# A change to a kernel

A Trainium2 kernel in Tile for eight cores. Each change is traced through the code before it is run; then its result is given, and at the end why.

## The inputs

From the reference program:

~~~python
D_MODEL = 1024
BATCH = 1
SEQ = 128
DEPTH = 1
DEC_BATCH = 1
DEC_SEQ = 512
PAST_LEN = 128
GRID_W = 64
N_FOUR_GROUPS = 4
FOUR_GROUP = 128
FOUR_W = N_FOUR_GROUPS * FOUR_GROUP
N_HEADS = 4
HEAD_K = 128
HEAD_V = 128
HGRN_K_W = N_HEADS * HEAD_K
HGRN_V_W = N_HEADS * HEAD_V
D_FF = 2816
CHUNK = 32
N_MOD = 9
EPS = 1e-6
IN_COLS = FOUR_W + 3 * HGRN_K_W + 2 * HGRN_V_W + 2 * D_MODEL
kernel_name = "hybrid_fnet_hgrn2_macaron_diffusion_step"
_drawn_inputs = setup_float32
def setup_float32(seed: int = 0) -> dict:
    key = jax.random.key(0)
    ks = jax.random.split(key, 17)
    n = jax.random.normal
    f32 = jnp.float32
    return {
        "x_prompt": n(ks[0], (BATCH, SEQ, D_MODEL), f32),
        "x_sample": n(ks[1], (DEC_BATCH, DEC_SEQ, D_MODEL), f32),
        "state_hgrn": 0.5 * n(ks[2], (DEC_BATCH, DEPTH, 2, N_HEADS, HEAD_K, HEAD_V), f32),
        "c": n(ks[3], (DEC_BATCH, D_MODEL), f32),
        "c_ctx": n(ks[4], (D_MODEL,), f32),
        "w_mod": 0.5 * D_MODEL ** -0.5 * n(ks[5], (DEPTH, D_MODEL, N_MOD * D_MODEL), f32),
        "b_mod": 0.01 * n(ks[6], (DEPTH, N_MOD * D_MODEL), f32),
        "norm_pre": 1.0 + 0.05 * n(ks[7], (DEPTH, 3, D_MODEL), f32),
        "norm_post": 1.0 + 0.05 * n(ks[8], (DEPTH, 3, D_MODEL), f32),
        "ffn_w_in": D_MODEL ** -0.5 * n(ks[9], (DEPTH, 2, D_MODEL, 2 * D_FF), f32),
        "ffn_w_out": D_FF ** -0.5 * n(ks[10], (DEPTH, 2, D_FF, D_MODEL), f32),
        "w_in": D_MODEL ** -0.5 * n(ks[11], (DEPTH, D_MODEL, IN_COLS), f32),
        "w_four": FOUR_W ** -0.5 * n(ks[12], (DEPTH, FOUR_W, D_MODEL), f32),
        "hgrn_gain": 1.0 + 0.05 * n(ks[13], (DEPTH, HGRN_V_W), f32),
        "w_hgrn": HGRN_V_W ** -0.5 * n(ks[14], (DEPTH, HGRN_V_W, D_MODEL), f32),
        "w_out": D_MODEL ** -0.5 * n(ks[15], (DEPTH, D_MODEL, D_MODEL), f32),
        "lb_logits": 0.5 * n(ks[16], (DEPTH + 1, 2, HGRN_K_W), f32),
    }
def setup_float32(seed=0):
    import zlib
    import numpy as np
    out = dict(_drawn_inputs(seed))
    spreads = {}
    factors = {'state_hgrn': 8.0, 'norm_post': 3.451, 'hgrn_gain': 6.248}
    for name, (base, spread) in spreads.items():
        noise = np.random.default_rng([zlib.crc32(name.encode()), seed]).standard_normal(out[name].shape)
        drawn = base * np.exp(spread * noise) if base else spread * noise
        out[name] = __import__('jax').numpy.asarray(drawn.astype(out[name].dtype))
    for name, factor in factors.items():
        out[name] = (out[name] * factor).astype(out[name].dtype)
    return out
def setup_inputs():
    return {k: jnp.asarray(v).astype(jnp.bfloat16) for k, v in setup_float32(0).items()}
~~~

## The kernel

This version passes the check below. Parts that the changes do not touch are left out, as marked.

~~~python
import numpy as np
import concourse.bass as bass
from concourse import mybir
AF = mybir.ActivationFunctionType
ALU = mybir.AluOpType
BF = mybir.dt.bfloat16
F32 = mybir.dt.float32
I32 = mybir.dt.int32
GROUPS = [list(range(8))]
D = 1024
KT = 8
FF = 352
HT = [(0, 128), (128, 128), (256, 96)]
EPS = 1e-6
LEVELS = (64, 32, 16)
RC, RR, RQ = -2.502279370065361, 1.2635614835234765, (-0.8379350324279482, 0.6923508244933989)
SHARE = {
    "W1": "W0", "hT30": "hT10", "hT31": "hT11", "Wm": "W0", "wo2": "wmB",
    "rcv0_01": "rcv0", "rcv1_01": "rcv1", "rcv0_11": "rcv2", "rcv1_11": "rcv3",
    "rcv0_02": "rcv0", "rcv1_02": "rcv1", "rcv0_12": "rcv2", "rcv1_12": "rcv3", "ya0": "wmB", "ya1": "W0",
    "th": "x00", "lf": "x01", "cc_": "x10", "ct": "x11", "dg0": "x02", "dg1": "x12", "gsnd": "snd0", "eq": "hT10", "ek": "hT11",
    "Dl0": "junk", "Dl1": "junk2", "Dl2": "xo", "ma0": "G1", "mb0": "A2", "ma1": "B2", "sall": "wq", "yr": "k2", "orc": "kf",
    "wmA": "am", "yo0": "xo", "yo1": "wz", "b30x": "b10x", "b31x": "b11x", "osnd": "Eq", "ysnd": "uT",
}
BLK = (0, 1, 3, 4)
def input_shard_spec():
    allax = ("core_a", "core_b", "hbm")
    return {
        "ffn_w_out": (None, None, allax, None),
        "state_hgrn": (None, None, "hbm", ("core_a", "core_b"), None, None),
        "lb_logits": (None, "hbm", ("core_a", "core_b")),
    }
def _tables():
# ... lines 34 to 43 left out
    for h in range(2):
        half = slice(64 * h, 64 * h + 64)
        ch[h, :, 64 * h:64 * h + 64] = cp[:, half] / 16
        ch[h, :, 128 + 64 * h:192 + 64 * h] = -sp[:, half] / 16
    masks = np.zeros((2, 128, 4, 128))
    s, t = np.meshgrid(np.arange(128), np.arange(128), indexing="ij")
    for li, L in enumerate(LEVELS):
        same = (s // (2 * L)) == (t // (2 * L))
# ... lines 52 to 60 left out
BLK = (0, 1, 3, 4)
class Plan:
    def __init__(self):
        self.ev, self.tasks, self.pe, self.dve, self.act, self.n = {}, [], 0.0, 0.0, 0.0, 0
        self.fill = None
    def spawn(self, gen, bias=0.0, at=0.0):
        self.n += 1
        t = {"g": gen, "ready": at, "bias": bias, "n": self.n, "want": None}
        self.tasks.append(t)
        self._next(t)
    def _next(self, t):
        try:
            w = next(t["g"])
            t["want"] = w if isinstance(w, str) else tuple(w) + (0, 0, 0, True, 0)[len(w):]
        except StopIteration:
            self.tasks.remove(t)
    def done(self, name, lat=0.0):
        self.ev[name] = self.now + lat
    def run(self):
        while self.tasks:
# ... lines 81 to 103 left out
            else:
                pe, lat, dve, wait, act = w
                end = st
                if pe:
# ... lines 108 to 115 left out
                if dve:
                    self.dve = max(self.dve, t0 if wait else st) + dve
                    if wait:
                        end = max(end, self.dve)
                t["ready"] = end + lat
            self.now = t["ready"]
            self._next(t)
def kernel(tc, ins, outs):
    with tc.manual_schedule():
        _kernel(tc, ins, outs)
def _kernel(tc, ins, outs):
# ... lines 127 to 139 left out
    V, A_, P_, T_ = nc.vector, nc.scalar, nc.gpsimd, nc.tensor
    plan = Plan()
# ... lines 142 to 144 left out
    with pool as sb, psb as pb, psd as pd:
        cnt = [0]
        def S(shape, dt=BF, name=None, tag=None, bufs=None):
            cnt[0] += 1
            nm = name or f"t{cnt[0]}"
            kw = {}
            if bufs is not None:
                kw["bufs"] = bufs
            return sb.tile(shape, dt, name=nm, tag=tag or SHARE.get(nm, nm), **kw)
        def big(dt=F32):
            cnt[0] += 1
            return pb.tile([128, 512 if dt == F32 else 1024], dt, name=f"big{cnt[0]}", tag="big")
        def mm(o, l, r, st, sp):
            T_.matmul(o, lhsT=l, rhs=r, start=st, stop=sp)
        def flat(t):
            return t[:].rearrange("p a b -> p (a b)")
        cspecs, copen, K = [], {}, {}
        def coll(name, shapes):
            cspecs.append((name, shapes))
        def cadvance():
            if not cspecs:
                copen.clear()
                return
            name, shapes = cspecs.pop(0)
            tiles = [S(sh, dt, nm) for sh, dt, nm in shapes]
            cm = tc.collective(replica_groups=GROUPS, shared_outs=[t[:] for t in tiles], sems=len(tiles))
            cc = cm.__enter__()
            copen.update(name=name, cm=cm, cc=cc, tiles=tiles, i=0, w=0, inc=[])
        def csend(name, src, pat, gather, wait=True):
            assert copen["name"] == name, (copen["name"], name)
            i, cc, tl = copen["i"], copen["cc"], copen["tiles"]
            kw = {"repeat" if gather else "rearrange": pat}
            inc = cc.remote_dma_broadcast_einops(tl[i][:], src, remote_sem=cc.sems[i], **kw)
            copen["inc"].append(inc)
            copen["i"] += 1
            if wait:
                cwait(name)
            return tl[i]
        def cwait(name):
            assert copen["name"] == name, (copen["name"], name)
            w, cc, tl = copen["w"], copen["cc"], copen["tiles"]
            cc.wait_inc(cc.sems[w], copen["inc"][w], acquire=[tl[w][:]])
            copen["w"] += 1
            if copen["w"] == len(tl):
                copen["cm"].__exit__(None, None, None)
                cadvance()
        coll("mA", [([128, 8, 4], F32, "mAe")])
        coll("mB", [([128, 8, 14], F32, "mBe")])
        for b in range(2):
            f_ = [([128, 8, 4, 40], BF, f"rcv{i}_{b}1") for i in range(2)]
            if b == 0:
                coll("f10", f_)
            else:
                coll("h20f11", [([128, 8, KT, 40], BF, "hT20")] + f_)
                coll("h21", [([128, 8, KT, 40], BF, "hT21")])
        coll("gab", [([128, 8, 2, 80], BF, "grc")])
        coll("y", [([128, 8, 80], BF, "yr")])
        coll("o", [([128, 8, 80], BF, "orc")])
        for b in range(2):
            coll(f"h3{b}", [([128, 8, KT, 40], BF, f"hT3{b}")])
        for b in range(2):
            coll(f"f2{b}", [([128, 8, 4, 40], BF, f"rcv{i}_{b}2") for i in range(2)])
            if b == 0:
                coll("kv", [([128, 8, 128], BF, "sall")])
        for b in range(2):
            coll(f"out{b}", [([40, 8, D], BF, f"ya{b}")])
        cadvance()
        onesd = S([128, 128], BF, "onesd")
        V.memset(onesd[:], 0.5 / D)
        warm = pd.tile([128, 512], F32, name="warm", tag="warm")
        def fill(n):
            for _ in range(n):
                mm(warm[:, 0:128], onesd[:], onesd[:], True, True)
        plan.fill = fill
        ld = nc.sync.dma_start
        ld2 = nc.scalar.dma_start
        rowsB = S([16, 128], BF, "rowsB")
        ident = S([128, 128], BF, "ident")
        rowsA = S([126, 128], BF, "rowsA")
        wmA = S([128, KT, 256], BF, "wmA")
# ... lines 225 to 243 left out
        def load_ffn(i, split, mid=lambda: None):
            src = ins["ffn_w_in"][0, i].rearrange("(k p) c -> p k c", p=128)
            W = K.pop("W2t") if i else S([128, 2 * KT * FF + 3 * D], BF, f"W{i}")
            wg = W[:, 0:KT * FF].rearrange("p (k c) -> p k c", k=KT)
            wu = W[:, KT * FF:2 * KT * FF].rearrange("p (k c) -> p k c", k=KT)
            wo = W[:, 2 * KT * FF:].rearrange("p (t c) -> p t c", t=3)
            n = KT // split
            def inp(j):
                ld(wg[:, n * j:n * j + n, :], src[:, n * j:n * j + n, bass.ds(pid * FF, FF)])
                ld(wu[:, n * j:n * j + n, :], src[:, n * j:n * j + n, bass.ds(pid * FF + 2816, FF)])
            inp(0)
            def rest():
                for j in range(1, split):
                    inp(j)
                mid()
                ld(wo[:, 0:2, :], ins["ffn_w_out"][0, i, 0:256, :].rearrange("(t p) c -> p t c", p=128))
                ld(wo[0:96, 2, :], ins["ffn_w_out"][0, i, 256:352, :])
            return (wg, wu, wo), rest
        def mid():
            for t in range(3):
                ld(xs[1, t][0][:], xs[1, t][1])
        W1, w1rest = load_ffn(0, 2, mid)
        def gate(t):
            P_.memset(t[0:1, 0, 0:1], 0.0)
# ... lines 268 to 289 left out
        def newton(u, n, nm, rows=128):
            y, a, h = (S([rows, n], F32, nm + c) for c in "yah")
            V.tensor_scalar(y[:].bitcast(I32), u.bitcast(I32), -0.5, float(0x5F3759DF - 0x400000), ALU.mult, ALU.add)
            V.tensor_tensor(a[:], y[:], y[:], op=ALU.mult)
            V.tensor_tensor(a[:], a[:], u, op=ALU.mult)
            V.scalar_tensor_tensor(out=h[:], in0=a[:], scalar=RQ[0], in1=a[:], op0=ALU.add, op1=ALU.mult)
            V.scalar_tensor_tensor(out=y[:], in0=a[:], scalar=RR, in1=y[:], op0=ALU.subtract, op1=ALU.mult)
            V.scalar_tensor_tensor(out=y[:], in0=h[:], scalar=RQ[1], in1=y[:], op0=ALU.add, op1=ALU.mult)
            return y
# ... lines 299 to 304 left out
        def mods(p, w, i):
            for k in range(KT):
                mm(p[:, 2 * i:2 * i + 2], w[:, k, 128 * i:128 * i + 128], cond[:, k, :], k == 0, k == KT - 1)
        def mods_send(p, nt, nm):
            own = S([128, nt * 2], F32, nm + "o")
            V.tensor_copy(own[:], p[:, 0:2 * nt])
            return csend(nm, own[:], "R p f -> S p R f", True)
        def mods2(ev, nt, base, nm):
            md = S([128, 8 * nt, 2], F32, nm + "m")
            V.tensor_tensor(md[:], ev[:].rearrange("p r (i t) -> p (r i) t", t=2),
                            prm[:, base:base + 8 * nt].unsqueeze(2).to_broadcast([128, 8 * nt, 2]), op=ALU.add)
            return md
        junk = S([128, D], BF, "junk")
        junk2 = S([128, D], BF, "junk2")
        def sumsq(b, t):
            x_, n = xs[b, t][0], 128 if t < 2 else 64
            if t == 1:
                V.scalar_tensor_tensor(out=junk2[0:n, :], in0=x_[:], scalar=1.0, in1=x_[:], op0=ALU.mult,
                                       op1=ALU.mult, accum_out=ssb[b][0:n, t:t + 1])
            else:
                A_.activation(junk[0:n, :], x_[:], AF.Square, accum_out=ssb[b][0:n, t:t + 1])
        def scale_x(b):
            u = S([128, 3], F32, f"su{b}")
            V.tensor_scalar(u[:], ssb[b][:], 0.5 / D, 0.5 * EPS, ALU.mult, ALU.add)
            r = newton(u[:], 3, f"rn{b}")
            for t in range(3):
                x_, n = xs[b, t][0], 128 if t < 2 else 64
                V.tensor_scalar(x_[:], x_[:], r[0:n, t:t + 1], RC, ALU.mult, ALU.mult)
# ... lines 333 to 340 left out
        xo = S([80, D], BF, "xo")
# ... lines 342 to 350 left out
        wz, wq, wv, wu_ = (S([128, KT, 128], BF, n_) for n_ in ("wz", "wq", "wv", "wu_"))
# ... lines 352 to 370 left out
        KORD = ((0, 0), (1, 0), (0, 1), (1, 1), (0, 2), (1, 2), (2, 0), (2, 1))
        def x_transposes(b, ks, pt, t):
            x_, n = xs[b, t][0], 128 if t < 2 else 64
            for j, k in enumerate(ks):
                T_.transpose(pt[:, 320 * j + 128 * t:320 * j + 128 * t + n], x_[:, 128 * k:128 * k + 128], ident[0:n, 0:n])
        def x_evac(b, k, pt, j):
            h = hT1[b]
            for ty, o, i_ in ((1, h[:, k, :, 0:32], pt[:, 320 * j:320 * j + 256].rearrange("p (a b) -> p a b", a=8)),
                              (0, h[:, k, :, 32:40], pt[:, 320 * j + 256:320 * j + 320].rearrange("p (a b) -> p a b", a=8))):
                if k not in K3[1]:
                    V.tensor_scalar(o, i_, a1[:, k, ty:ty + 1], sh1[:, k, ty:ty + 1], ALU.mult, ALU.add)
                else:
                    A_.activation(o, i_, AF.Identity, scale=a1[:, k, ty:ty + 1], bias=sh1[:, k, ty:ty + 1])
        fill(12)
        pts = [big(BF) for _ in K3]
        for t in range(3):
            for ks_, pt in zip(K3, pts):
# ... lines 388 to 390 left out
        def pre_coef(sc, i, nm):
            a = S([128, KT, 2], F32, nm)
            V.scalar_tensor_tensor(out=a[:], in0=sc, scalar=1.0,
                                   in1=prm[:, 72 + 8 * i:80 + 8 * i].unsqueeze(2).to_broadcast([128, KT, 2]),
                                   op0=ALU.add, op1=ALU.mult)
            return a
        a1 = pre_coef(sc1, 0, "a1")
        def h1cols(b):
            return lambda k: hT1[b][:, k, :, :].rearrange("p a b -> p (a b)")
        def f11_send(i, snd):
            pat = "R p S a f -> S p R a f"
            if i == 0:
                yield "h2s0"
                rcvs["f1", 1, 0] = csend("h20f11", snd[:], pat, False, wait=False)
                plan.done("f110s")
                yield "h20"
                cwait("h20f11")
                plan.done("f110", 3.4)
                plan.done("f110w")
            else:
                yield "f110w"
                yield (0, 1.0)
                rcvs["f1", 1, 1] = csend("h20f11", snd[:], pat, False)
                plan.done("f111", 2.4)
                gate(wu_)
                Wm = S([128, 2 * KT * FF + 3 * D], BF, "Wm")
                K["wlg"] = Wm[:, 0:4096].rearrange("p (k c) -> p k c", k=KT)
                K["ttok"] = [Wm[:, 4096 + 2048 * i:6144 + 2048 * i].rearrange("p (t c) -> p t c", t=2) for i in range(2)]
                ld(wu_[:], wi[:, :, bass.ds(head * 128, 128)])
                ld(wgab[:], wi[:, :, bass.ds(pid * 256 + 3072, 256)])
                ld(tch[:], d_ch[bass.ds(dr, 1), :, :].rearrange("a p c -> p (a c)"))
                ld(ttokp[:], d_tokp[:, :])
        def ffn_task(nm, b, mv, W, first=None, wait=None):
            wg, wu, wo = W
            hid, pend = [], []
            if wait:
                yield wait
            def flush():
                while pend:
                    pend.pop(0)()
            def silu(pg, m):
                sg = S([128, 320], BF, tag="sg", bufs=2)
                A_.activation(sg[0:m, :], pg[0:m, 0:320], AF.Silu)
                return sg
            def gate_up(pu, sg, t, m):
                hd = S([128, 320], BF, tag=f"hid{t}", bufs=2)
                V.tensor_tensor(hd[0:m, :], pu[0:m, 0:320], sg[0:m, :], op=ALU.mult)
                hid.append(hd)
# ... lines 439 to 487 left out
        def add_pieces(nm, b, p, i):
            r_ = rcvs[nm, b, i]
            for R in range(8):
                mm(p[:, 0:160], ident[:], r_[:, R, :, :].rearrange("p a f -> p (a f)"), R == 0, R == 7)
        def meansq(sq, n, w, on):
            pn = big()
            mm(pn[:, 0:w], eps1[:], one1[0:1, 0:w], True, False)
            mm(pn[:, 0:w], eps2[:], one1[0:1, 0:w], False, False)
            for k in range(n):
                mm(pn[:, 0:w], on[:], sq[:, k, :] if n > 1 else sq, False, k == n - 1)
            return pn
        def residual(p_fn, parts, x, G, nm, out, sq_done=lambda: None):
            sq = S([128, KT, 40], BF, tag="sq", bufs=2)
            mg = S([128, KT, 40], F32, tag="mg", bufs=2)
# ... lines 502 to 543 left out
        def mod(m):
            return K["mB"][:, 8 * (m - 2):8 * (m - 1), :]
        def expand(c, nm):
            e = S([128, KT, 40], F32, nm)
            P_.tensor_copy(e[:, :, 0:32], c[:, :, 1:2].to_broadcast([128, KT, 32]))
            P_.tensor_copy(e[:, :, 32:40], c[:, :, 0:1].to_broadcast([128, KT, 8]))
            K[nm] = e
        def post_coef(g, i, f, nm):
            a = S([128, KT, 2], F32, nm)
            V.scalar_tensor_tensor(out=a[:], in0=g, scalar=f,
                                   in1=prm[:, 96 + 8 * i:104 + 8 * i].unsqueeze(2).to_broadcast([128, KT, 2]),
                                   op0=ALU.mult, op1=ALU.mult)
            return a
        dd, omd, sgn, nsgn, ndd = (dirt[:, i:i + 1] for i in range(5))
# ... lines 558 to 562 left out
        def second_x_task():
            yield (0, 3.3)
            for n_, ks_ in enumerate(K3):
                yield (0.55, 0)
                pt = big(BF)
                for t in range(3):
                    x_transposes(1, ks_, pt, t)
                yield (0, 0.1)
                for j, k in enumerate(ks_):
                    yield (0, 0, 0 if n_ == 1 else 0.54, False)
                    x_evac(1, k, pt, j)
            plan.done("h1B", 1.0)
# ... lines 575 to 611 left out
        x1, h2, hT2 = [None, None], [None, None], [None, None]
        def pieces_fn(nm, b):
            def f(p, i):
                yield f"{nm}{b}{i}"
                yield (0.65, 0.2)
                add_pieces(nm, b, p, i)
            return f
        def bound1(b):
            o = [None]
            yield f"f1{b}1"
            yield "mB"
            yield from residual(pieces_fn("f1", b), 2, xT[:, :, 40 * b:40 * b + 40], K["G1"], f"b1{b}", o,
                                lambda: plan.done(f"b1{b}s"))
            x1[b] = o[0]
            yield from prenorm(x1[b], K["A2"], K["B2"], f"b1{b}p", o)
            h2[b] = o[0]
            yield (0, 0)
            pat = "R p a f -> S p R a f"
            if b == 0:
                hT2[b] = csend("h20f11", h2[b][:], pat, True, wait=False)
                plan.done("h2s0")
                sent = plan.now
                yield "f110s"
                cwait("h20f11")
                plan.ev["h20"] = sent + 2.8
            else:
                hT2[b] = csend("h21", h2[b][:], pat, True)
                plan.done("h21", 3.0)
            yield (0, 0.2)
            if b == 1:
                gate(K["wlg"])
                ld(K["wlg"], wi[:, :, 2560:3072])
                for i in range(2):
                    ld(K["ttok"][i], d_tok[256 * i:256 * i + 256, :].rearrange("(t p) c -> p t c", p=128))
                ld(wh[:], ins["w_hgrn"][0].rearrange("(k p) c -> p k c", p=128))
                for i in range(4):
                    ld(wo2[:, 2 * i:2 * i + 2, :], ins["w_out"][0].rearrange("(k p) c -> p k c", p=128)[:, 2 * i:2 * i + 2, :])
        th = S([128, 640], F32, "th")
        lf = S([128, 640], F32, "lf")
        qs = S([128, 640], BF, "qs")
        tq = S([128, 640], BF, "tq")
        ks = S([128, 640], BF, "ks")
        vT = S([128, 640], BF, "vT")
        uT = S([128, 640], BF, "uT")
        cc_ = S([128, 640], F32, "cc_")
        ct = S([128, 640], F32, "ct")
        vv = S([128, 640], BF, "vv")
        gsnd = S([128, 8, 2, 80], BF, "gsnd")
        def proj(w, b, out, act):
            p = big()
            out.append(p)
            h = hT2[b]
            s0, p0 = (0, 256) if b == 0 else (64, 0)
            yield (0.53, 0)
            for k in range(KT):
                if k == 4:
                    yield (0.8, 0, 0, True, act)
                mm(p[:, s0:s0 + 256], w[:, k, :], h[:, :, k, 0:32], k == 0, k == KT - 1)
            for k in range(KT):
                mm(p[:, p0:p0 + 64], w[:, k, :], h[:, :, k, 32:40], k == 0, k == KT - 1)
        def qs_task(b, p):
            yield (0, 0.6)
            yield (0, 0, 0.4)
            c = slice(320 * b, 320 * b + 320)
            V.scalar_tensor_tensor(out=qs[:, c], in0=tq[:, c], scalar=1.0, in1=p[:, 0:320], op0=ALU.add, op1=ALU.mult)
            plan.done(f"qs{b}")
        def ln_task(b):
            c = slice(320 * b, 320 * b + 320)
            if b == 0:
                yield "b11s"
            else:
                yield (0, 0.5)
            yield (0, 0.1, 0, True, 1.85)
            A_.activation(lf[:, c], th[:, c], AF.Ln, scale=hl[:, 0:1], bias=hl[:, 1:2])
            plan.done(f"lf{b}")
            plan.act += 1.28
        def inproj_task(b):
            yield f"h2{b}"
            c = slice(320 * b, 320 * b + 320)
            o = []
            yield from proj(wz, b, o, 0.32)
            A_.activation(th[:, c], o[-1][:, 0:320], AF.Tanh, scale=0.5)
            (V if b == 0 else P_).tensor_scalar(ks[:, c], th[:, c], hl[:, 2:3], hl[:, 0:1], ALU.mult, ALU.add)
            if b == 0:
                plan.dve += 0.36
            plan.spawn(ln_task(b), bias=1.0, at=plan.now)
            yield from proj(wq, b, o, 0.32)
            A_.activation(tq[:, c], o[-1][:, 0:320], AF.Tanh, scale=0.5)
            plan.spawn(qs_task(b, o[-1]), bias=0.5, at=plan.now)
            yield from proj(wv, b, o, 0.32)
            A_.copy(vT[:, c], o[-1][:, 0:320])
            plan.done(f"v{b}", 0.5)
            plan.done(f"vp{b}")
        def extra_task(b):
            yield f"vp{b}"
            c = slice(320 * b, 320 * b + 320)
            o = []
            yield from proj(wu_, b, o, 0.32)
            A_.copy(uT[:, c], o[-1][:, 0:320])
            plan.done(f"u{b}", 0.5)
            for i in range(2):
                yield (0.65, 0)
                p = big()
                for k in range(KT):
                    if k == 4:
                        yield (0.65, 0, 0, True, 0.32)
                    mm(p[:, 0:320], wgab[:, k, 128 * i:128 * i + 128], hT2[b][:, :, k, :], k == 0, k == KT - 1)
                tg = S([128, 320], F32, tag="tgab", bufs=2)
                A_.activation(tg[:], p[:, 0:320], AF.Tanh, scale=0.5)
                P_.tensor_scalar(gsnd[:, :, i, 40 * b:40 * b + 40], tg[:].rearrange("p (a b) -> p a b", a=8), 0.5, 0.5, ALU.mult, ALU.add)
            if b == 1:
                yield (0, 1.0)
                K["grc"] = csend("gab", gsnd[:], "R p S a f -> S p R a f", False)
                plan.done("gab", 2.5)
        def blk(t, b, lo=0, hi=640):
            return t[:, lo:hi].rearrange("p (n b) -> p n b", b=b)
        dce = S([128, 5], F32, "dce")
        dcm = S([128, 5], F32, "dcm")
        Eq = S([128, 640], BF, "Eq")
        Ek = S([128, 640], BF, "Ek")
        q2 = S([128, 640], BF, "q2")
        k2 = S([128, 640], BF, "k2")
        kf = S([128, 640], BF, "kf")
        kb = S([128, 640], BF, "kb")
        Aa = S([128, 4, 640], BF, "am")
        eq = S([128, 640], F32, "eq")
        ek = S([128, 640], F32, "ek")
        dec = S([128, 5], F32, "dec")
        GR = ((0, 256), (256, 640))
        def hgrn_task(g):
            lo, hi = GR[g]
            w = hi - lo
            nb = w // 128
            b0 = lo // 128
            c = slice(lo, hi)
            def bk(t, b):
                return t[:, 0:w].rearrange("p (n b) -> p n b", b=b)
            f = w / 256
            sub_eng = P_ if g == 1 else V
            yield f"lf{g}"
            yield (0, 0.1, 0.58 * f)
            V.tensor_tensor_scan(cc_[:, c], amask[:, c], lf[:, c], 0.0, ALU.mult, ALU.add)
            yield (0, 0.1, 0.4 * f)
            V.scalar_tensor_tensor(out=ct[:, c], in0=lf[:, c], scalar=ndd, in1=cc_[:, c], op0=ALU.mult, op1=ALU.add)
            Dl, El = [None] * 4, [None] * 4
            def level_sub(li):
                Dl[li] = S([128, 384], F32, tag=SHARE.get(f"Dl{li}", f"Dl{li}"))
                if li < 3:
                    L = LEVELS[li]
                    ref = blk(cc_, 2 * L, lo, hi)[:, :, L - 1:L].to_broadcast([128, w // (2 * L), 2 * L])
                    eng = sub_eng if li < 2 else V
                    eng.tensor_tensor(bk(Dl[li], 2 * L), blk(ct, 2 * L, lo, hi), ref, op=ALU.subtract)
                else:
                    ref = blk(cc_, 16, lo, hi)[:, :, 7:8].to_broadcast([128, w // 16, 16])
                    V.tensor_tensor(bk(Dl[li], 16), blk(ct, 16, lo, hi), ref, op=ALU.subtract)
                    V.tensor_scalar(Dl[li][:, 0:w], Dl[li][:, 0:w], 40.0, -40.0, ALU.min, ALU.max)
            def level_exp(li):
                E = S([128, 384], BF, tag="El", bufs=2)
                E2 = E
                if li < 3:
                    L = LEVELS[li]
                    A_.activation(bk(E, 2 * L)[:, :, 0:L], bk(Dl[li], 2 * L)[:, :, 0:L], AF.Exp, scale=-1.0)
                    A_.activation(bk(E, 2 * L)[:, :, L:], bk(Dl[li], 2 * L)[:, :, L:], AF.Exp)
                else:
                    A_.activation(E[:, 0:w], Dl[li][:, 0:w], AF.Exp, scale=sgn)
                    E2 = S([128, 384], BF, "El2")
                    A_.activation(E2[:, 0:w], Dl[li][:, 0:w], AF.Exp, scale=nsgn)
                El[li] = (E, E2)
            def level_mul(li):
                E, E2 = El[li]
                X = S([128, 384], BF, tag="Xl", bufs=2)
                Y = S([128, 384], BF, tag="Yl", bufs=2)
                V.tensor_tensor(X[:, 0:w], qs[:, c], E[:, 0:w], op=ALU.mult)
                V.tensor_tensor(Y[:, 0:w], ks[:, c], E2[:, 0:w], op=ALU.mult)
                return X, Y
            def level_mm(li, X, Y):
                pa = big()
                for n in range(nb):
                    mm(pa[:, 128 * n:128 * n + 128], Y[:, 128 * n:128 * n + 128], X[:, 128 * n:128 * n + 128], True, True)
                return pa
            def level_mask(li, pa):
                V.tensor_tensor(blk(Aa[:, li, :], 128, lo, hi), pa[:, 0:w].rearrange("p (n b) -> p n b", b=128),
                                maskt[:, li:li + 1, :].to_broadcast([128, nb, 128]), op=ALU.mult)
            if g == 1:
                level_sub(0)
                level_sub(1)
            yield (0, 0.1, 0.2 + 0.75 * f)
            nbb = lambda t: blk(t, 128, lo, hi)
            V.tensor_scalar(dce[:, b0:b0 + nb], nbb(cc_)[:, :, 127], dd, None, ALU.mult)
            V.tensor_scalar(dcm[:, b0:b0 + nb], nbb(cc_)[:, :, 127], omd, None, ALU.mult)
            V.scalar_tensor_tensor(out=nbb(eq), in0=nbb(ct), scalar=sgn,
                                   in1=dce[:, b0:b0 + nb].unsqueeze(2).to_broadcast([128, nb, 128]), op0=ALU.mult, op1=ALU.add)
            V.scalar_tensor_tensor(out=nbb(ek), in0=nbb(ct), scalar=nsgn,
                                   in1=dcm[:, b0:b0 + nb].unsqueeze(2).to_broadcast([128, nb, 128]), op0=ALU.mult, op1=ALU.add)
            yield (0, 0, 0, True, 0.1 + 0.6 * f)
            A_.activation(dec[:, b0:b0 + nb], nbb(cc_)[:, :, 127], AF.Exp)
            A_.activation(Ek[:, c], ek[:, c], AF.Exp)
            A_.activation(Eq[:, c], eq[:, c], AF.Exp)
            exp_done = plan.now
            if g == 0:
                for li in (0, 1):
                    yield (0, 0, 0.34 * f, False)
                    level_sub(li)
            yield (0, 0, 0.34 * f, False)
            level_sub(2)
            yield (0, 0, 0.6 * f, False)
            level_sub(3)
            yield (0, 0, 0, True, 0.4 * f)
            level_exp(0)
            yield f"qs{g}"
            yield f"v{g}"
            yield (0.2, 0, 0, True, 0.25 * f)
            pvt = big(BF)
            for n in range(nb):
                T_.transpose(pvt[:, 128 * n:128 * n + 128], vT[:, lo + 128 * n:lo + 128 * n + 128], ident[:])
            A_.copy(vv[:, c], pvt[:, 0:w])
            yield (0, 0.1, 0.42 * f)
            V.tensor_tensor(k2[:, c], ks[:, c], Ek[:, c], op=ALU.mult)
            V.tensor_tensor(q2[:, c], qs[:, c], Eq[:, c], op=ALU.mult)
            yield (0.2, 0.1)
            pk = big(BF)
            for n in range(nb):
                T_.transpose(pk[:, 128 * n:128 * n + 128], k2[:, lo + 128 * n:lo + 128 * n + 128], ident[:])
            yield (0, 0, 0, True, 1.1 * f)
            level_exp(1)
            A_.activation(kf[:, c], pk[:, 0:w], AF.Copy, scale=omd)
            A_.activation(kb[:, c], pk[:, 0:w], AF.Copy, scale=dd)
            if g == 1:
                V.tensor_copy(kf[:, 256:384], pk[:, 0:128])
            plan.done(f"kf{g}", 0.9)
            yield (0, 0.1, 0.42 * f)
            xy = level_mul(0)
            yield (0.2 * f, 0.2)
            pa = level_mm(0, *xy)
            for li in (1, 2, 3):
                yield (0, 0.1, 0.42 * f)
                xy = level_mul(li)
                if li < 3:
                    level_exp(li + 1)
                    plan.act += 0.4 * f
                yield (0, 0.0, 0.36 * f)
                level_mask(li - 1, pa)
# ... lines 854 to 858 left out
        def cols(t, n):
            return t[:, 128 * BLK[n]:128 * BLK[n] + 128]
        gg = {}
        def g_task(b):
            yield "v1"
            yield (0.9, 0)
            p = big()
            for i in range(4):
                for k in range(KT):
                    mm(p[:, 40 * i:40 * i + 40], K["wlg"][:, k, 128 * i:128 * i + 128], h2[b][:, k, :], k == 0, k == KT - 1)
            g_ = S([128, 160], F32, f"gg{b}")
            tg = S([128, 160], F32, f"tg{b}")
            A_.activation(tg[:], p[:, 0:160], AF.Tanh, scale=0.5)
            yield (0, 0.4)
            V.scalar_tensor_tensor(out=g_[:], in0=tg[:], scalar=1.0, in1=p[:, 0:160], op0=ALU.add, op1=ALU.mult)
            P_.tensor_tensor(g_[:].rearrange("p (a b) -> p a b", a=4), g_[:].rearrange("p (a b) -> p a b", a=4),
                             hgain[:].unsqueeze(2).to_broadcast([128, 4, 40]), op=ALU.mult)
            gg[b] = g_
        def state_task():
            yield "kf0"
            yield "kf1"
            yield (0.5, 0)
            pkv = big()
            for j in range(3):
                mm(pkv[:, 128 * j:128 * j + 128], cols(kf, j), cols(vv, j), True, False)
                mm(pkv[:, 128 * j:128 * j + 128], cols(kb, 3 - j), cols(vv, 3 - j), False, True)
            mm(pkv[:, 384:512], kf[:, 256:384], vv[:, 256:384], True, True)
            yield (0, 0.1, 0.4)
            dA = S([128, 5], F32, "dA")
            dB = S([128, 5], F32, "dB")
            V.tensor_scalar(dA[:], dec[:], omd, None, ALU.mult)
            V.tensor_scalar(dB[:], dec[:], dd, None, ALU.mult)
            for j in range(3):
                V.tensor_tensor(dA[:, BLK[j]:BLK[j] + 1], dA[:, BLK[j]:BLK[j] + 1], dB[:, BLK[3 - j]:BLK[3 - j] + 1], op=ALU.add)
            SA = S([128, 4, 128], BF, "SA")
            SB = S([128, 4, 128], BF, "SB")
            cur = st0
            for j in range(4):
                A_.activation(SA[:, j, :], cur[:], AF.Copy, scale=omd)
                V.tensor_scalar(SB[:, 3 - j, :], cur[:], dd, None, ALU.mult)
                if j < 3:
                    yield (0, 0.1, 0.26)
                    nx = S([128, 128], F32, f"st{j + 1}")
                    V.scalar_tensor_tensor(out=nx[:], in0=cur[:], scalar=dA[:, BLK[j]:BLK[j] + 1], in1=pkv[:, 128 * j:128 * j + 128],
                                           op0=ALU.mult, op1=ALU.add)
                    cur = nx
            sfin = S([128, 128], BF, "sfin")
            A_.copy(sfin[:], pkv[:, 384:512])
            K["sfin"], K["SA"], K["SB"] = sfin, SA, SB
            plan.done("state", 0.8)
        def kv_task():
            yield "f201"
            yield (0, -2.0)
            sall = csend("kv", K["sfin"][:], "R p f -> S p R f", True)
            plan.done("kvs", 0.0)
            yield (0, 3.0)
            for d_ in range(2):
                ld(outs[2][0, 0, d_].rearrange("h k v -> k h v"), sall[:, d_::2, :])
        def o_task():
            yield "state"
            yield "lv0"
            yield "lv1"
            po = [big(), big()]
            osnd = S([128, 8, 2, 40], BF, "osnd")
            for n in (0, 1, 2, 3, 4):
                yield (0.35, 0)
                pt_ = po[0] if n < 2 else po[1]
                o_ = pt_[:, 128 * n:128 * n + 128] if n < 2 else pt_[:, 128 * (n - 2):128 * (n - 2) + 128]
                cs = slice(128 * n, 128 * n + 128)
                if n != 2:
                    j = BLK.index(n)
                    mm(o_, K["SA"][:, j, :], q2[:, cs], True, False)
                    mm(o_, K["SB"][:, j, :], q2[:, cs], False, False)
                for li in range(4):
                    mm(o_, vv[:, cs], Aa[:, li, cs], n == 2 and li == 0, li == 3)
                if n == 1:
                    A_.mul(osnd[:, :, 0, 0:32], po[0][:, 0:256].rearrange("p (a b) -> p a b", a=8), 0.5)
                if n == 2:
                    A_.mul(osnd[:, :, :, 32:40].rearrange("p s b f -> p b s f"), po[1][:, 0:128].rearrange("p (b s f) -> p b s f", b=2, s=8), 0.5)
            A_.mul(osnd[:, :, 1, 0:32], po[1][:, 128:384].rearrange("p (a b) -> p a b", a=8), 0.5)
            yield "ys"
            yield (0, 0.3)
            K["orc"] = csend("o", osnd[:].rearrange("p s b f -> p s (b f)"), "R p S f -> S p R f", False)
            plan.done("os")
            K["W2t"] = S([128, 2 * KT * FF + 3 * D], BF, "W1")
            P_.memset(K["W2t"][0:1, 0:1], 0.0)
            K["W2"], w2rest = load_ffn(1, 2)
            w2rest()
            plan.done("o", 2.0)
        def four_task():
            yield "u0"
            yield "u1"
            PQ = S([128, 5, 256], BF, "PQ")
            for n0, n1 in ((0, 2), (2, 4), (4, 5)):
                yield (0.25, 0)
                pp = big()
                for n in range(n0, n1):
                    mm(pp[:, 256 * (n - n0):256 * (n - n0) + 256], uT[:, 128 * n:128 * n + 128], tch[:], True, True)
                A_.copy(PQ[:, n0:n1, :].rearrange("p a b -> p (a b)"), pp[:, 0:256 * (n1 - n0)])
            yield (0, 1.5)
            py, pyp = big(), big()
            yield (1.0, 0)
            for n in range(4):
                q_ = PQ[:, BLK[n], :]
                mm(py[:, 0:512], q_[:, 0:128], K["ttok"][n // 2][:, n % 2, 0:512], n == 0, False)
                mm(py[:, 0:512], q_[:, 128:256], K["ttok"][n // 2][:, n % 2, 512:1024], False, n == 3)
                if n == 1:
                    yield (1.2, 0)
            mm(pyp[:, 0:128], PQ[:, 2, 0:128], ttokp[:, 0:128], True, False)
            mm(pyp[:, 0:128], PQ[:, 2, 128:256], ttokp[:, 128:256], False, True)
            yield (0, 0)
            ysnd = S([128, 8, 2, 40], BF, "ysnd")
            A_.copy(ysnd[:, :, :, 0:32].rearrange("p s b f -> p b s f"), py[:, 0:512].rearrange("p (b s f) -> p b s f", b=2, s=8))
            A_.copy(ysnd[:, :, :, 32:40].rearrange("p s b f -> p b s f"), pyp[:, 0:128].rearrange("p (b s f) -> p b s f", b=2, s=8))
            yield "gab"
            yield (0, -2.0)
            K["yr"] = csend("y", ysnd[:].rearrange("p s b f -> p s (b f)"), "R p S f -> S p R f", False)
            plan.done("ys", 0.0)
            yield (0, 2.0)
            plan.done("y", 0)
        x2, hT3 = [None, None], [None, None]
        ma = {}
        def fl(ap):
            return ap.rearrange("p r i f -> p (r i) f")
        def v40(p):
            return p[:, 0:320].rearrange("p (a b) -> p a b", b=40)
        def brancha_task(b):
            yield "y"
            yield "gab"
            yield "os"
            p = big()
            for k in range(KT):
                if k % 2 == 0:
                    yield (0.5, 0)
                for r in range(8):
                    mm(p[:, 40 * k:40 * k + 40], wf[:, r // 2, 128 * k:128 * k + 128], K["yr"][:, r, 40 * b:40 * b + 40], r == 0, r == 7)
            yield (0, 0, 0.4)
            m_ = S([128, KT, 40], F32, f"ma{b}")
            V.tensor_tensor(m_[:], v40(p), fl(K["grc"][:, 0:4, :, 40 * b:40 * b + 40]), op=ALU.mult)
            ma[b] = m_
            plan.done(f"ba{b}", 0.3)
        def front_task():
            yield "o"
            yield (0, 0, 0.45)
            os_ = S([128, 4, 80], F32, "os_")
            ov = K["orc"][:].rearrange("p (h d) f -> p h d f", d=2)
            V.tensor_tensor(os_[:], ov[:, :, 0, :], ov[:, :, 1, :], op=ALU.add)
            osq = S([128, 4, 80], BF, "osq")
# ... lines 1007 to 1041 left out
            V.tensor_tensor(m_[:], v40(p), fl(K["grc"][:, 4:8, :, 40 * b:40 * b + 40]), op=ALU.mult)
# ... lines 1043 to 1048 left out
            def p_fn(p, i):
                yield (0.85, 0.2)
                for kk in range(4):
                    k = 4 * i + kk
                    for r in range(KT):
                        mm(p[:, 40 * kk:40 * kk + 40], wo2[:, r, 128 * k:128 * k + 128], mg_[:, r, :], r == 0, r == KT - 1)
# ... lines 1055 to 1064 left out
        def ffn2_task(b):
            yield f"h3{b}"
            yield from ffn_task("f2", b, lambda k: hT3[b][:, :, k, :], K["W2"])
        def final_task(b):
            yield f"f2{b}1"
            o = [None]
            yield from residual(pieces_fn("f2", b), 2, x2[b][:], K["G3"], f"b3{b}", o)
            x3b = S([128, KT, 40], BF, f"x3b{b}")
            A_.copy(x3b[:], o[0][:])
            yield (0, 0.4)
            yield (0.5, 0, 0.35)
            pt3 = big(BF)
            for k in range(KT):
                T_.transpose(pt3[0:40, 128 * k:128 * k + 128], x3b[:, k, :], ident[:])
            yo = S([40, D], BF, f"yo{b}")
            V.tensor_copy(yo[:, 0:512], pt3[0:40, 0:512])
            A_.copy(yo[:, 512:1024], pt3[0:40, 512:1024])
            yield "f2s"
            yield (0, 0)
            ya = csend(f"out{b}", yo[:], "R p f -> S p R f", True)
            ld(outs[1][0, 256 * b:256 * b + 256, :].rearrange("(r p) c -> p r c", p=32), ya[0:32, :, :])
            ld(outs[0][0, 64 * b:64 * b + 64, :].rearrange("(r p) c -> p r c", p=8), ya[32:40, :, :])
        plan.spawn(ffn_task("f1", 0, h1cols(0), W1, first=accA), bias=0.3)
        plan.spawn(second_x_task(), bias=0.8)
        plan.spawn(modsB_task(), bias=0.8)
        plan.spawn(bound1(0), bias=0.5)
        plan.spawn(ffn_task("f1", 1, h1cols(1), W1, wait="h1B"), bias=0.2)
        plan.spawn(bound1(1), bias=1.5)
        plan.spawn(inproj_task(0), bias=0.1)
        plan.spawn(hgrn_task(0), bias=0.7)
        plan.spawn(inproj_task(1), bias=0.5)
        plan.spawn(hgrn_task(1), bias=0.6)
        plan.spawn(state_task(), bias=0.4)
        plan.spawn(extra_task(0))
        plan.spawn(extra_task(1))
        plan.spawn(g_task(0))
        plan.spawn(g_task(1))
        plan.spawn(four_task(), bias=0.1)
        plan.spawn(kv_task())
        plan.spawn(o_task(), bias=0.5)
        for b in range(2):
            plan.spawn(brancha_task(b))
        plan.spawn(front_task(), bias=0.6)
        for b in range(2):
            plan.spawn(merge_task(b), bias=0.5 - 0.5 * b)
        for b in range(2):
            plan.spawn(ffn2_task(b))
        for b in range(2):
            plan.spawn(final_task(b), bias=0.5)
        plan.run()
~~~

## The check

Each version is built for the chip and then run in the instruction-level simulator with its race detector on. The run must end, and the outputs must be finite and agree with the reference within bounds. A version can fail by a data race, a semaphore race, a deadlock, NaN or inf, wrong values, a read of memory that it has not written, or a refusal by the build. The simulator fills memory that was never written with NaN and refuses most reads of bytes that still belong to an earlier tile. Tile gives a tile its slot at its first write; tiles of one tag take their slots in the order in which the code first writes them, while other ready work may be reordered; a deadlock over slots is found when the kernel is built.

## Change 1, to the kernel above

~~~diff
--- before.py
+++ after.py
@@ -197,9 +197,7 @@
             else:
                 coll("h20f11", [([128, 8, KT, 40], BF, "hT20")] + f_)
                 coll("h21", [([128, 8, KT, 40], BF, "hT21")])
-        coll("gab", [([128, 8, 2, 80], BF, "grc")])
-        coll("y", [([128, 8, 80], BF, "yr")])
-        coll("o", [([128, 8, 80], BF, "orc")])
+        coll("gyo", [([128, 8, 2, 80], BF, "grc"), ([128, 8, 80], BF, "yr"), ([128, 8, 80], BF, "orc")])
         for b in range(2):
             coll(f"h3{b}", [([128, 8, KT, 40], BF, f"hT3{b}")])
         for b in range(2):
@@ -405,13 +403,13 @@
                 plan.done("f110s")
                 yield "h20"
                 cwait("h20f11")
-                plan.done("f110", 3.4)
+                plan.done("f110", 0.8)
                 plan.done("f110w")
             else:
                 yield "f110w"
                 yield (0, 1.0)
                 rcvs["f1", 1, 1] = csend("h20f11", snd[:], pat, False)
-                plan.done("f111", 2.4)
+                plan.done("f111", 0.7)
                 gate(wu_)
                 Wm = S([128, 2 * KT * FF + 3 * D], BF, "Wm")
                 K["wlg"] = Wm[:, 0:4096].rearrange("p (k c) -> p k c", k=KT)
@@ -635,8 +633,12 @@
                 cwait("h20f11")
                 plan.ev["h20"] = sent + 2.8
             else:
-                hT2[b] = csend("h21", h2[b][:], pat, True)
-                plan.done("h21", 3.0)
+                hT2[b] = csend("h21", h2[b][:], pat, True, wait=False)
+                plan.done("h21s")
+                sent = plan.now
+                yield "h21w"
+                cwait("h21")
+                plan.ev["h21"] = sent + 3.0
             yield (0, 0.2)
             if b == 1:
                 gate(K["wlg"])
@@ -670,9 +672,11 @@
             for k in range(KT):
                 mm(p[:, p0:p0 + 64], w[:, k, :], h[:, :, k, 32:40], k == 0, k == KT - 1)
         def qs_task(b, p):
-            yield (0, 0.6)
+            yield (0, 0.2)
+            yield (0, 0.1, 0, True, 0.32)
+            c = slice(320 * b, 320 * b + 320)
+            A_.activation(tq[:, c], p[:, 0:320], AF.Tanh, scale=0.5)
             yield (0, 0, 0.4)
-            c = slice(320 * b, 320 * b + 320)
             V.scalar_tensor_tensor(out=qs[:, c], in0=tq[:, c], scalar=1.0, in1=p[:, 0:320], op0=ALU.add, op1=ALU.mult)
             plan.done(f"qs{b}")
         def ln_task(b):
@@ -695,8 +699,7 @@
             if b == 0:
                 plan.dve += 0.36
             plan.spawn(ln_task(b), bias=1.0, at=plan.now)
-            yield from proj(wq, b, o, 0.32)
-            A_.activation(tq[:, c], o[-1][:, 0:320], AF.Tanh, scale=0.5)
+            yield from proj(wq, b, o, 0)
             plan.spawn(qs_task(b, o[-1]), bias=0.5, at=plan.now)
             yield from proj(wv, b, o, 0.32)
             A_.copy(vT[:, c], o[-1][:, 0:320])
@@ -721,8 +724,8 @@
                 P_.tensor_scalar(gsnd[:, :, i, 40 * b:40 * b + 40], tg[:].rearrange("p (a b) -> p a b", a=8), 0.5, 0.5, ALU.mult, ALU.add)
             if b == 1:
                 yield (0, 1.0)
-                K["grc"] = csend("gab", gsnd[:], "R p S a f -> S p R a f", False)
-                plan.done("gab", 2.5)
+                K["grc"] = csend("gyo", gsnd[:], "R p S a f -> S p R a f", False, wait=False)
+                plan.done("gab")
         def blk(t, b, lo=0, hi=640):
             return t[:, lo:hi].rearrange("p (n b) -> p n b", b=b)
         dce = S([128, 5], F32, "dce")
@@ -738,6 +741,15 @@
         ek = S([128, 640], F32, "ek")
         dec = S([128, 5], F32, "dec")
         GR = ((0, 256), (256, 640))
+        def vt_task(g):
+            lo, hi = GR[g]
+            yield f"v{g}"
+            yield (0.2, 0, 0, True, 0.3)
+            pvt = big(BF)
+            for n in range((hi - lo) // 128):
+                T_.transpose(pvt[:, 128 * n:128 * n + 128], vT[:, lo + 128 * n:lo + 128 * n + 128], ident[:])
+            A_.copy(vv[:, lo:hi], pvt[:, 0:hi - lo])
+            plan.done(f"vv{g}", 0.5)
         def hgrn_task(g):
             lo, hi = GR[g]
             w = hi - lo
@@ -747,7 +759,6 @@
             def bk(t, b):
                 return t[:, 0:w].rearrange("p (n b) -> p n b", b=b)
             f = w / 256
-            sub_eng = P_ if g == 1 else V
             yield f"lf{g}"
             yield (0, 0.1, 0.58 * f)
             V.tensor_tensor_scan(cc_[:, c], amask[:, c], lf[:, c], 0.0, ALU.mult, ALU.add)
@@ -759,7 +770,7 @@
                 if li < 3:
                     L = LEVELS[li]
                     ref = blk(cc_, 2 * L, lo, hi)[:, :, L - 1:L].to_broadcast([128, w // (2 * L), 2 * L])
-                    eng = sub_eng if li < 2 else V
+                    eng = P_ if li < 2 or g == 0 else V
                     eng.tensor_tensor(bk(Dl[li], 2 * L), blk(ct, 2 * L, lo, hi), ref, op=ALU.subtract)
                 else:
                     ref = blk(cc_, 16, lo, hi)[:, :, 7:8].to_broadcast([128, w // 16, 16])
@@ -782,7 +793,7 @@
                 X = S([128, 384], BF, tag="Xl", bufs=2)
                 Y = S([128, 384], BF, tag="Yl", bufs=2)
                 V.tensor_tensor(X[:, 0:w], qs[:, c], E[:, 0:w], op=ALU.mult)
-                V.tensor_tensor(Y[:, 0:w], ks[:, c], E2[:, 0:w], op=ALU.mult)
+                (P_ if g == 0 or li < 2 else V).tensor_tensor(Y[:, 0:w], ks[:, c], E2[:, 0:w], op=ALU.mult)
                 return X, Y
             def level_mm(li, X, Y):
                 pa = big()
@@ -792,9 +803,12 @@
             def level_mask(li, pa):
                 V.tensor_tensor(blk(Aa[:, li, :], 128, lo, hi), pa[:, 0:w].rearrange("p (n b) -> p n b", b=128),
                                 maskt[:, li:li + 1, :].to_broadcast([128, nb, 128]), op=ALU.mult)
-            if g == 1:
-                level_sub(0)
-                level_sub(1)
+            if g == 0:
+                yield "h21s"
+            for li in range(3 if g == 0 else 2):
+                level_sub(li)
+            if g == 0:
+                plan.done("h21w")
             yield (0, 0.1, 0.2 + 0.75 * f)
             nbb = lambda t: blk(t, 128, lo, hi)
             V.tensor_scalar(dce[:, b0:b0 + nb], nbb(cc_)[:, :, 127], dd, None, ALU.mult)
@@ -808,23 +822,14 @@
             A_.activation(Ek[:, c], ek[:, c], AF.Exp)
             A_.activation(Eq[:, c], eq[:, c], AF.Exp)
             exp_done = plan.now
-            if g == 0:
-                for li in (0, 1):
-                    yield (0, 0, 0.34 * f, False)
-                    level_sub(li)
-            yield (0, 0, 0.34 * f, False)
-            level_sub(2)
+            if g == 1:
+                yield (0, 0, 0.34 * f, False)
+                level_sub(2)
             yield (0, 0, 0.6 * f, False)
             level_sub(3)
             yield (0, 0, 0, True, 0.4 * f)
             level_exp(0)
             yield f"qs{g}"
-            yield f"v{g}"
-            yield (0.2, 0, 0, True, 0.25 * f)
-            pvt = big(BF)
-            for n in range(nb):
-                T_.transpose(pvt[:, 128 * n:128 * n + 128], vT[:, lo + 128 * n:lo + 128 * n + 128], ident[:])
-            A_.copy(vv[:, c], pvt[:, 0:w])
             yield (0, 0.1, 0.42 * f)
             V.tensor_tensor(k2[:, c], ks[:, c], Ek[:, c], op=ALU.mult)
             V.tensor_tensor(q2[:, c], qs[:, c], Eq[:, c], op=ALU.mult)
@@ -839,12 +844,12 @@
             if g == 1:
                 V.tensor_copy(kf[:, 256:384], pk[:, 0:128])
             plan.done(f"kf{g}", 0.9)
-            yield (0, 0.1, 0.42 * f)
+            yield (0, 0.3, 0.21 * f)
             xy = level_mul(0)
             yield (0.2 * f, 0.2)
             pa = level_mm(0, *xy)
             for li in (1, 2, 3):
-                yield (0, 0.1, 0.42 * f)
+                yield (0, 0.1, 0.21 * f if g == 0 or li < 2 else 0.42 * f)
                 xy = level_mul(li)
                 if li < 3:
                     level_exp(li + 1)
@@ -877,6 +882,8 @@
         def state_task():
             yield "kf0"
             yield "kf1"
+            yield "vv0"
+            yield "vv1"
             yield (0.5, 0)
             pkv = big()
             for j in range(3):
@@ -895,7 +902,7 @@
             cur = st0
             for j in range(4):
                 A_.activation(SA[:, j, :], cur[:], AF.Copy, scale=omd)
-                V.tensor_scalar(SB[:, 3 - j, :], cur[:], dd, None, ALU.mult)
+                P_.tensor_scalar(SB[:, 3 - j, :], cur[:], dd, None, ALU.mult)
                 if j < 3:
                     yield (0, 0.1, 0.26)
                     nx = S([128, 128], F32, f"st{j + 1}")
@@ -938,8 +945,11 @@
             A_.mul(osnd[:, :, 1, 0:32], po[1][:, 128:384].rearrange("p (a b) -> p a b", a=8), 0.5)
             yield "ys"
             yield (0, 0.3)
-            K["orc"] = csend("o", osnd[:].rearrange("p s b f -> p s (b f)"), "R p S f -> S p R f", False)
-            plan.done("os")
+            K["orc"] = csend("gyo", osnd[:].rearrange("p s b f -> p s (b f)"), "R p S f -> S p R f", False, wait=False)
+            cwait("gyo")
+            cwait("gyo")
+            plan.done("os", 0.3)
+            cwait("gyo")
             K["W2t"] = S([128, 2 * KT * FF + 3 * D], BF, "W1")
             P_.memset(K["W2t"][0:1, 0:1], 0.0)
             K["W2"], w2rest = load_ffn(1, 2)
@@ -971,11 +981,8 @@
             A_.copy(ysnd[:, :, :, 0:32].rearrange("p s b f -> p b s f"), py[:, 0:512].rearrange("p (b s f) -> p b s f", b=2, s=8))
             A_.copy(ysnd[:, :, :, 32:40].rearrange("p s b f -> p b s f"), pyp[:, 0:128].rearrange("p (b s f) -> p b s f", b=2, s=8))
             yield "gab"
-            yield (0, -2.0)
-            K["yr"] = csend("y", ysnd[:].rearrange("p s b f -> p s (b f)"), "R p S f -> S p R f", False)
+            K["yr"] = csend("gyo", ysnd[:].rearrange("p s b f -> p s (b f)"), "R p S f -> S p R f", False, wait=False)
             plan.done("ys", 0.0)
-            yield (0, 2.0)
-            plan.done("y", 0)
         x2, hT3 = [None, None], [None, None]
         ma = {}
         def fl(ap):
@@ -983,8 +990,6 @@
         def v40(p):
             return p[:, 0:320].rearrange("p (a b) -> p a b", b=40)
         def brancha_task(b):
-            yield "y"
-            yield "gab"
             yield "os"
             p = big()
             for k in range(KT):
@@ -1092,6 +1097,8 @@
         plan.spawn(bound1(1), bias=1.5)
         plan.spawn(inproj_task(0), bias=0.1)
         plan.spawn(hgrn_task(0), bias=0.7)
+        plan.spawn(vt_task(0))
+        plan.spawn(vt_task(1))
         plan.spawn(inproj_task(1), bias=0.5)
         plan.spawn(hgrn_task(1), bias=0.6)
         plan.spawn(state_task(), bias=0.4)
~~~

### Trace

1. The hunks in order.
 - Collectives `gab`, `y`, `o` become one `gyo` with tiles `grc`, `yr`, `orc`, and three semaphores.
 - `f110` and `f111` plan latencies shrink.
 - The `h21` wait is split from its send by plan events `h21s` and `h21w`.
 - The `tq` tanh moves into `qs_task`.
 - The `gab` send loses its wait.
 - `vt_task` takes over the `vv` transposes and uses a `big` bank.
 - Some `level_sub` and `Y` multiplies move to GpSimd (tiles `Dl0..2`, `Yl`).
 - `hgrn_task(0)` waits for `h21s` and gives `h21w`.
 - `state_task` waits for `vv0` and `vv1`, and its `SB` writes move to GpSimd.
 - `o_task` does three `cwait("gyo")`.
 - The `y` wait and event go, and `brancha_task` waits on `os` alone.

2. Plan latencies. `plan.done("f110", 0.8)` only moves the modelled time at which a task resumes. The receive itself is still ordered by `cwait("h20f11")` before it, so no data edge depends on the number.

3. Does the `h21` split close a cycle of plan events? `bound1(1)` sends, then marks `h21s`. `hgrn_task(0)` needs `lf0` and `h21s`. `ln_task(0)` waits on `b11s`, which `bound1(1)` marks in its residual, before the send. `hgrn_task(0)` then issues `level_sub(0..2)` and marks `h21w`, and `bound1(1)` does `cwait("h21")`. `inproj_task(1)` waits for `h21`, which is set after that. The event chain is acyclic.

4. Index bookkeeping of `gyo`. On entry `i=0, w=0`. `extra_task(1)` sends `tl[0]` = `grc`. `four_task` waits for `gab` and sends `tl[1]` = `yr`. `o_task` waits for `ys` and sends `tl[2]` = `orc`. The three waits use `sems[0]`, `sems[1]`, `sems[2]` with their own increments, and `w` reaches 3, which closes the collective and opens `h30`. Each tile has its own semaphore, so one send cannot satisfy another's wait. Shapes match the old entries.

5. Who reads before the waits? `brancha_task` reads `K["yr"]` and `K["grc"]` after `os`, marked after two waits. `front_task` starts at `o`, marked after the third. The printed readers are ordered. `merge_task` is partly left out; its printed `grc` read is not shown to lack an edge.

6. Engine legality of the moves. `P_.tensor_tensor(Y, ks, E2)` and the moved subtractions read `ks`, `E2`, `ct` and `cc_`, all made by `S`, thus SBUF. `SB` reads `cur`, which is `st0` or `nx`, again from `S`. The Trainium skill's PSUM page states that GpSimd cannot touch PSUM, and no moved operand is a `big` tile.

7. Are moved producers in place? `tq[:, c]` is written in `qs_task` just before the `scalar_tensor_tensor` that reads it. Its bank `p` was already held until that op. `vv` is written in `vt_task`; `state_task` waits for both events, and `o_task` waits for `state`. Both halves, 0:256 and 256:640, are covered. `SB` columns 3, 2, 1, 0 are still all written.

8. Tags of the merged tiles. `SHARE` is untouched: `"yr": "k2"` and `"orc": "kf"`. Each tag has no `bufs` override and the local tiles `k2` and `kf` use the same names as tags. When does `gyo` open? `cadvance()` runs inside the final `cwait("h21")`, builds all tiles and enters `tc.collective(..., shared_outs=[t[:] for t in tiles], ...)`.

9. Before the change, `y` was entered only when `gab` had been waited for in `extra_task(1)`, after a `wu_` projection and two gate projections of batch 1. `o` was entered only after `y` had been received. Thus `yr` and `orc` were handed over as shared outputs late, around or after the work of `k2` and `kf`. After the change all three are handed over at the `h21` wait.

10. Where do `k2` and `kf` stand there? `hgrn_task(1)` needs `lf1`, which needs `inproj_task(1)`, which needs event `h21`, which is set after `cwait("h21")`. So the writes `k2[:, 256:640]` and `kf[:, 256:640]` always come after `gyo` is entered. The writes of `hgrn_task(0)` sit after `level_exp(0)` and `qs0`, so they most likely come after it too. No schedule of the plan lets `k2` or `kf` be finished at entry.

11. What does the entry do with the slots? `shared_outs` offers these buffers to the seven peers, which write them remotely; the offer is sound only when the slot belongs to `yr` and `orc`. If entry takes the slots, `yr` owns the `k2` slot, and the write of `k2` needs `yr` released. `yr` is released after `brancha_task`, which needs `os`, `state`, `kf1` and so `k2`. That is a cycle. In the other order, with `k2` written first by `hgrn_task(0)`, the entry waits for the release of `k2`, whose last reader is in `hgrn_task(1)`. That task needs `hT2[1]` users and the GpSimd `ks` and `level_sub` behind the entry. It is a cycle too.

12. If the slot were taken only at the local send, local order would hold for `orc`: `state` precedes the `orc` send. Then a peer's write would need a per-send handshake with this core. The printed lines show one entry per collective and no such handshake, so the remaining reading is either safe or a race on `k2`. The printed `h20f11` entry fits the entry-time reading: its pieces have `rcv2` and `rcv3`, apart from the `rcv0` and `rcv1` of `f10`.

13. Remaining places. `Dl0` to `Dl2` of group 0 reuse `junk`, `junk2` and `xo`, and group 1 needs them after group 0's exponentials, as before; part of `hgrn_task` and the `run` scheduler are left out. PSUM `big` use stays one bank per step, with `pvt` merely moved.

14. Weighing. Bookkeeping, engines and producers hold. The one serious finding is step 11: `yr` and `orc` are shared out while their tag mates `k2` and `kf` still have all or part of their life ahead, and both slot orders close a cycle that the build would find. The doubt is whether entry claims the slots. The forecast is a deadlock over slots, with a race on `k2` as the lesser alternative.

Verdict before the run: it deadlocks (chance of passing: 38 in 100).

### Result

The version deadlocked.

~~~text
concourse.bass_interp.DeadlockException: Deadlock detected!
Tile k2_433 (needed by I-1147, InstTensorTensor from kernel.py::834) is waiting for a slot of tag 'k2' (without tag= or offset=, a tile's tag is its name) of pool 'sb' (bufs=1); all of that tag's slots are held by yr_1096.
If the tiles on a line above must be live at the same time, raise bufs= for their tag or give some of them another tag.
Core 0, ins I-1148, InstTensorTensor from kernel.py::835 deadlocked waiting for instruction I-1147, InstTensorTensor from kernel.py::834 to start in instruction I-1148
Core 0, ins I-1165, InstMatmult from kernel.py::839 deadlocked waiting for instruction I-1147, InstTensorTensor from kernel.py::834 to complete in instruction I-1165
Core 0, ins I-1166, InstMatmult from kernel.py::839 deadlocked waiting for instruction I-1147, InstTensorTensor from kernel.py::834 to complete in instruction I-1166
Core 0, ins I-1166, InstMatmult from kernel.py::839 deadlocked waiting for instruction I-1165, InstMatmult from kernel.py::839 to start in instruction I-1166
Core 0, ins I-1168, InstMatmult from kernel.py::158 deadlocked waiting for instruction I-1166, InstMatmult from kernel.py::839 to start in instruction I-1168
Core 0, ins I-1168, InstMatmult from kernel.py::158 deadlocked waiting for instruction I-1165, InstMatmult from kernel.py::839 to start in instruction I-1168
Core 0, ins I-1169, InstMatmult from kernel.py::158 deadlocked waiting for instruction I-1168, InstMatmult from kernel.py::158 to start in instruction I-1169
Core 0, ins I-1170, InstMatmult from kernel.py::158 deadlocked waiting for instruction I-1169, InstMat
~~~

## Trying a fix

Step 11 found this: yr_1096 holds the k2 slot while k2_433 (I-1147, line 834) waits. "orc": "kf" is the same slip. Both need slots dead at entry; rcv0 and rcv1, idle between collectives f10 and f20, add no space, unlike new tags.

~~~diff
--- before.py
+++ after.py
@@ -20,5 +20,5 @@
     "rcv0_02": "rcv0", "rcv1_02": "rcv1", "rcv0_12": "rcv2", "rcv1_12": "rcv3", "ya0": "wmB", "ya1": "W0",
     "th": "x00", "lf": "x01", "cc_": "x10", "ct": "x11", "dg0": "x02", "dg1": "x12", "gsnd": "snd0", "eq": "hT10", "ek": "hT11",
-    "Dl0": "junk", "Dl1": "junk2", "Dl2": "xo", "ma0": "G1", "mb0": "A2", "ma1": "B2", "sall": "wq", "yr": "k2", "orc": "kf",
+    "Dl0": "junk", "Dl1": "junk2", "Dl2": "xo", "ma0": "G1", "mb0": "A2", "ma1": "B2", "sall": "wq", "yr": "rcv0", "orc": "rcv1",
     "wmA": "am", "yo0": "xo", "yo1": "wz", "b30x": "b10x", "b31x": "b11x", "osnd": "Eq", "ysnd": "uT",
 }
~~~

The f10 pieces are read before the h21 wait opens gyo, and f20 opens only after h31, likely behind every read of yr and orc. Each needs 1280 bytes per partition in a 2560-byte slot, so space is unchanged. The remaining risk is a second fault hidden by the first, such as a cycle through the GpSimd subtractions and the Dl or El slots, since the message is cut. A pass is more likely than not. Chance of passing: 80 in 100.

The patched version passed the check.

The pass confirms that moving `yr` and `orc` off `k2` and `kf` cures the fault; the patched version was not run on a chip. The move of `orc` was not tested alone. No order is added between tasks and no hunk of the change is given up. Both tiles now share slots with the `f10` and `f20` pieces, so `gyo` opens only once the `f10` pieces are released. That `h31` lies behind every read of `yr` and `orc` was a guess at left-out lines of `front_task` and `merge_task`.

## Why change 1 failed

The rule that decides the case is that a collective's receive tiles take their slots when it is entered, not when the local send is traced. It follows from `shared_outs=[t[:] for t in tiles]` in `cadvance`, and the message bears it out for `yr`; for `orc` the layout is the same, but the message does not name it. In the passing kernel `y` opened only after `extra_task(1)` had sent `gab` and declared its wait, likely after `k2` was first written.

On a chip. The build stops while the instructions are being ordered, so no program exists and nothing reaches a chip.

The trace in hindsight. The forecast was right. Steps 8, 10 and 11 decided it.

Step 13 is false in "stays one bank per step": `po = [big(), big()]` and `py, pyp = big(), big()` take two each.

Step 11's opposite order, "It is a cycle too", and step 14's "both slot orders close a cycle" are guesses, not run. Step 6's claim that `st0` comes from `S` rests on left-out lines.

The result settles step 12's doubt: entry claims the slot. Its race on `k2` was not seen in any run; the patched version moves `yr` and `orc` off both tags.

To carry over. When collectives are merged so that their receive tiles are claimed at an earlier entry, check every `SHARE` partner of those tiles: its first write must precede the new entry and its last read must not wait for work behind that entry, or its whole life must follow the receive tile's release (as with the `f20` pieces on `rcv0` and `rcv1` in the repair), or the tags must differ or get more `bufs`.
